# A change to a kernel

A Trainium2 kernel in Tile. Each change is traced through the code before it is run; then its result is given, and at the end why.

## The inputs

From the reference program:

~~~python
D_MODEL = 1024
BATCH = 1
SEQ = 512
DEPTH = 2
GRID_W = 64
CTX_LEN = 256
N_MIXERS = 2
N_LAYERS_A = (DEPTH + N_MIXERS - 1) // N_MIXERS
N_LAYERS_B = DEPTH // N_MIXERS
N_MOD = 6
NORM_EPS = 1e-6
CHUNK = 128
GMLP_WIDTH = 2 * D_MODEL
GMLP_GROUP_CH = 128
GMLP_GROUPS = GMLP_WIDTH // GMLP_GROUP_CH
LN_EPS = 1e-5
RWKV_HEAD = 64
RWKV_HEADS = D_MODEL // RWKV_HEAD
DECAY_LORA = 64
AAA_LORA = 64
GATE_LORA = 160
GN_EPS = 64e-5
N_DIR = 2
N_GROUPS = 4
EXPERTS_PER_GROUP = 8
N_EXPERTS = N_GROUPS * EXPERTS_PER_GROUP
EXPERT_HIDDEN = 512
TOP_K = 2
MOE_BLOCK = 128
HEAD_DIM = 64
BLOCK = 128
A_HEADS = 8
A_KV_HEADS = 2
A_WINDOW = 128
B_HEADS = 8
B_CONFIGS = ((128, 1), (512, 4), (2048, 16))
NUM_BUCKETS = 32
MAX_DISTANCE = 2048
C_HEADS = 16
C_Q_RANK = 256
C_KV_RANK = 128
C_NOPE = 64
C_ROPE = 32
C_V = 64
ROPE_THETA = 10000.0
EPS = 1e-6
A_WIDTH = A_HEADS * HEAD_DIM
A_KV_WIDTH = A_KV_HEADS * HEAD_DIM
B_WIDTH = B_HEADS * HEAD_DIM
AB_WIDTH = A_WIDTH + B_WIDTH
def setup_inputs(seed=0):
    out = dict(first_inputs(seed))
    for name, value in second_inputs(seed + 1).items():
        if name != "x":
            out[name + "_2"] = value
    return out
def setup_inputs(seed=0):
    import zlib
    import numpy as np
    out = dict(_drawn_inputs(seed))
    spreads = {}
    factors = {'ga_b_in': 4.689,
     'ga_ln_g': 3.171,
     'ga_ln_b': 8.0,
     'ga_b_out': 4.057,
     'rw_w1': 6.46,
     'rw_w2': 7.443,
     'rw_a1': 2.755,
     'rw_k_k': 2.849,
     'rw_ln_g': 2.81,
     'rw_ln_b': 8.0,
     'moe_b_grp': 4.407,
     'moe_b_exp': 7.235,
     'norm_w_2': 8.0,
     'ab_sinks_2': 8.0,
     'c_q_norm_2': 8.0,
     'c_kv_norm_2': 8.0,
     'final_norm_2': 2.817}
    for name, (base, spread) in spreads.items():
        noise = np.random.default_rng([zlib.crc32(name.encode()), seed]).standard_normal(out[name].shape)
        drawn = base * np.exp(spread * noise) if base else spread * noise
        out[name] = jnp.asarray(drawn.astype(out[name].dtype))
    for name, factor in factors.items():
        out[name] = (out[name] * factor).astype(out[name].dtype)
    return out
~~~

## The kernel

This version passes the check below. Parts that the changes do not touch are left out, as marked.

~~~python
import math
from contextlib import ExitStack
import numpy as np
import concourse.bass as bass
import concourse.tile as tile
from concourse import mybir
from concourse.masks import make_identity
F32 = mybir.dt.float32
F32R = mybir.dt.float32r
BF = mybir.dt.bfloat16
I32 = mybir.dt.int32
U32 = mybir.dt.uint32
# ... lines 13 to 18 left out
KD = D // P
# ... lines 20 to 32 left out
    K = Ctx()
    nc = tc.nc
    K.tc, K.nc, K.A, K.out, K.es = tc, nc, A, out, es
    c = es.enter_context(tc.tile_pool(name="const", bufs=1))
    K.const = c
    K.ident = c.tile([P, P], F32, name="ident")
    make_identity(nc, K.ident)
    K.nhalf = c.tile([P, 8], F32, name="nhalf")
    nc.vector.memset(K.nhalf, -0.5)
    K.dram = es.enter_context(tc.tile_pool(name="dram", bufs=1, space=DRAM))
    K.nw = 0
    K.was = ExitStack()
# ... lines 45 to 47 left out
def open_wa(K, name, n=4, raw=3, side="left"):
    K.wn = n, raw
    K.wa = K.was.enter_context(K.tc.tile_pool(name=name, bufs=1, side=side))
def half(K, src, h, n=2048, tag="wh"):
# ... lines 52 to 54 left out
def split(nc, x, hi, lo):
    nc.scalar.copy(hi, x)
# ... lines 57 to 59 left out
    def __init__(self, K, src, n=4096, pool=None):
# ... lines 61 to 81 left out
    K.x = pool.tile([P, nt, D], F32, name="xall")
# ... lines 83 to 94 left out
        self.K, self.l, self.p = K, l, p
# ... lines 96 to 108 left out
        K, l, s = self.K, self.l, self.s
# ... lines 110 to 150 left out
def bc_row(K, pool, src, n, tag, bufs=None, name=None):
# ... lines 152 to 154 left out
def mod_row(K, pool, rows, z, vec, tag, bufs=None):
    r = rows[z:z + 1, vec, :]
    return bc_row(K, pool, bass.AP(tensor=r.tensor, offset=r.offset, ap=[[0, P], [1, D]]), D, tag, bufs)
def mod_rows(K, pool, rows, vec, tag, bufs=None):
    r = rows[0:1, vec, :]
    return bc_row(K, pool, bass.AP(tensor=r.tensor, offset=r.offset, ap=[[0, P], [4 * D, 2], [1, D]]), 2 * D, tag, bufs)
def rms_T(K, pool, pp, x, t, rs, dst, tt, scale_shift, ntok=P):
# ... lines 162 to 186 left out
def rms_T2(K, pool, pp, x, rs, dst, tt, scale_shift, xn=None):
# ... lines 188 to 205 left out
def gmlp(K, ada, step, xpool):
    nc, tc, A = K.nc, K.tc, K.A
    col, rows = ada.col, ada.rows
    with tc.tile_pool(name="gm", bufs=1) as s, tc.tile_pool(name="gmt", bufs=2) as s2, \
            tc.tile_pool(name="gmp", bufs=4, space=PSUM) as p, tc.tile_pool(name="gmq", bufs=3, space=PSUM) as q:
# ... lines 211 to 215 left out
        with tc.tile_pool(name="gmh", bufs=1) as sh, ExitStack() as eu:
# ... lines 217 to 219 left out
            with tc.tile_pool(name="gmx", bufs=2) as sx:
# ... lines 221 to 283 left out
        with tc.tile_pool(name="gmo", bufs=2) as so:
            r1 = rows[0:1, GT1, :]
            for nb in range(2):
# ... lines 287 to 291 left out
                for t in range(NT):
                    vh = so.tile([P, 2, 2048], F32R, name="vh")
                    nc.scalar.copy(vh[:, 0, :], v[:, t, :])
# ... lines 295 to 302 left out
def modulated(K, xpool):
    with K.tc.tile_pool(name="ada", bufs=1) as s, K.tc.tile_pool(name="adap", bufs=1, space=PSUM) as p:
# ... lines 305 to 315 left out
def moe(K, l, nt, rows):
# ... lines 317 to 322 left out
    with tc.tile_pool(name="mo", bufs=1, side="right") as s:
# ... lines 324 to 332 left out
        with tc.tile_pool(name="mox", bufs=2) as s2, tc.tile_pool(name="mow", bufs=1) as wb, \
                tc.tile_pool(name="mop", bufs=2, space=PSUM) as p:
# ... lines 335 to 363 left out
        with tc.tile_pool(name="moc", bufs=3, side="right") as s2:
# ... lines 365 to 378 left out
def overflow(K, s, l, nt, hrow, ybuf, ov):
# ... lines 380 to 386 left out
    with tc.If(some > 0):
        with tc.tile_pool(name="ovt", bufs=2) as s2, tc.tile_pool(name="ovp", bufs=1, space=PSUM) as p:
# ... lines 389 to 394 left out
        with tc.For_i(0, NE, 1) as e:
            with tc.tile_pool(name="ovn", bufs=1) as s1:
# ... lines 397 to 399 left out
                with tc.For_i(0, n, 1) as j:
                    with tc.tile_pool(name="ovx", bufs=1) as s2, tc.tile_pool(name="ovq", bufs=2, space=PSUM) as p:
# ... lines 402 to 427 left out
            R = r2.tile([P, P], F16, name="R")
# ... lines 429 to 433 left out
def split_psum(nc, pool, ps, dst):
    nc.scalar.copy(dst[0], ps)
# ... lines 436 to 465 left out
def expert_out(K, s2, p, hT, w):
    nc = K.nc
    yo = s2.tile([P, D], F32, name="yo")
    for h in range(2):
# ... lines 470 to 472 left out
        (nc.vector.tensor_copy if h else nc.scalar.copy)(yo[:, h * 512:(h + 1) * 512], pd)
# ... lines 474 to 479 left out
def route(K, s, l, nt, rows, hrow, idx, wgt):
# ... lines 481 to 484 left out
    with tc.tile_pool(name="ro", bufs=1) as r1, tc.tile_pool(name="rt", bufs=2) as r2, \
            tc.tile_pool(name="rp", bufs=2, space=PSUM) as p:
# ... lines 487 to 509 left out
        for t in range(nt + 1):
# ... lines 511 to 519 left out
            if t > 0:
                u = t - 1
                h2T = r2.tile([P, KD, P], F32, name="h2T")
                for h in range(2):
# ... lines 524 to 526 left out
                        nc.tensor.transpose(pt[:, j, :], h2[u][:, k * P:(k + 1) * P], K.ident)
                    (nc.vector.tensor_copy if h else nc.scalar.copy)(h2T[:, 4 * h:4 * h + 4, :], pt)
                pl = p.tile([P, 36], F32, name="pl")
                for k in range(KD):
                    nc.tensor.matmul(pl, lhsT=h2T[:, k, :], rhs=wr[:, k, :], start=(k == 0), stop=(k == KD - 1))
                nc.vector.tensor_tensor(out=lg[:, u, :], in0=pl, in1=br, op=OP.add)
        nc.vector.tensor_copy(gl[:, :, 0:4], lg[:, :, 0:4])
        gm = r1.tile([P, nt, 8], F32, name="gm")
        gi = r1.tile([P, nt, 8], U32, name="gi")
        grp = r1.tile([P, nt, 1], F32, name="grp")
        for t in range(nt):
            nc.vector.max(gm[:, t, :], gl[:, t, :])
            nc.vector.max_index(gi[:, t, :], gm[:, t, :], gl[:, t, :])
        nc.vector.tensor_copy(grp, gi[:, :, 0:1])
        eg = r1.tile([P, nt, 4], F32, name="eg")
        nc.vector.tensor_tensor(out=eg, in0=lg[:, :, 0:4], in1=gm[:, :, 0:1].to_broadcast([P, nt, 4]), op=OP.subtract)
        nc.scalar.activation(eg, eg, AF.Exp)
        pg = r1.tile([P, nt, 1], F32, name="pgrp")
        nc.vector.tensor_reduce(out=pg, in_=eg, axis=mybir.AxisListType.X, op=OP.add)
        oh = r1.tile([P, nt, 4], F32, name="oh")
        nc.vector.tensor_tensor(out=oh, in0=i32_[:, None, 0:4].to_broadcast([P, nt, 4]),
                                in1=grp.to_broadcast([P, nt, 4]), op=OP.is_equal)
        el = r1.tile([P, nt, 4, EPG], F32, name="el")
        for t in range(nt):
            nc.vector.tensor_tensor(out=el[:, t], in0=lg[:, t, 4:36].rearrange("p (g j) -> p g j", j=EPG),
                                    in1=oh[:, t, :, None].to_broadcast([P, 4, EPG]), op=OP.mult)
        es = r1.tile([P, nt, EPG], F32, name="es")
        nc.vector.tensor_reduce(out=es, in_=el.rearrange("p t g j -> p t j g"), axis=mybir.AxisListType.X, op=OP.add)
        em = r1.tile([P, nt, 8], F32, name="em")
        ei = r1.tile([P, nt, 8], U32, name="ei")
        for t in range(nt):
            nc.vector.max(em[:, t, :], es[:, t, :])
            nc.vector.max_index(ei[:, t, :], em[:, t, :], es[:, t, :])
        d10 = r1.tile([P, nt, 1], F32, name="d10")
        nc.vector.tensor_tensor(out=d10, in0=em[:, :, 1:2], in1=em[:, :, 0:1], op=OP.subtract)
        nc.scalar.activation(d10, d10, AF.Exp)
        den = r1.tile([P, nt, 1], F32, name="den")
        nc.vector.scalar_tensor_tensor(den, d10, 1.0, pg, op0=OP.add, op1=OP.mult)
        nc.vector.reciprocal(wgt[:, :, 0:1], den)
        nc.vector.tensor_tensor(out=wgt[:, :, 1:2], in0=wgt[:, :, 0:1], in1=d10, op=OP.mult)
        ek = r1.tile([P, nt, 2], F32, name="ek")
        nc.vector.tensor_copy(ek, ei[:, :, 0:2])
        nc.vector.scalar_tensor_tensor(ek, grp.to_broadcast([P, nt, 2]), float(EPG), ek, op0=OP.mult, op1=OP.add)
        E = r1.tile([P, 2, nt, NE], F32, name="E")
        for k in range(2):
            nc.vector.tensor_tensor(out=E[:, k], in0=i32_[:, None, :].to_broadcast([P, nt, NE]),
                                    in1=ek[:, :, k:k + 1].to_broadcast([P, nt, NE]), op=OP.is_equal)
        Es = r1.tile([P, nt, NE], F16, name="Es")
        nc.vector.tensor_tensor(out=Es, in0=E[:, 0], in1=E[:, 1], op=OP.add)
        pr = p.tile([P, NT, NE], F32, name="pr", bufs=1)
        for t in range(nt):
            for u in range(t):
                nc.tensor.matmul(pr[:, t, :], lhsT=ones, rhs=Es[:, u, :], start=(u == 0), stop=False)
            nc.tensor.matmul(pr[:, t, :], lhsT=tri, rhs=Es[:, t, :], start=(t == 0), stop=True)
        rk = s.tile([P, 2, nt, 1], F32, name="rk")
        for k in range(2):
            tmp = r2.tile([P, nt, NE], F32, name="rtmp")
            nc.vector.tensor_tensor(out=tmp, in0=E[:, k], in1=pr[:, :nt, :], op=OP.mult)
            nc.vector.tensor_reduce(out=rk[:, k], in_=tmp, axis=mybir.AxisListType.X, op=OP.add)
        EC = s.tile([P, 2, nt, 2, NE], F16, name="EC")
        extra = s.tile([1, NE + 1], I32, name="extra")
        for k in range(2):
            for c in range(2):
                nc.vector.tensor_tensor(out=EC[:, k, :, c, :], in0=E[:, k],
                                        in1=tokid[:, c * k, :, None].to_broadcast([P, nt, NE]), op=OP.mult)
        slots(K, r2, p, nt, rk, EC, i128, idx.rearrange("p (c e) -> p c e", c=2))
        pc = p.tile([1, NE], F32, name="pc", bufs=1)
        for t in range(nt):
            nc.tensor.matmul(pc, lhsT=ones[:, 0:1], rhs=Es[:, t, :], start=(t == 0), stop=(t == nt - 1))
        cn = r1.tile([1, NE], F32, name="cn")
        nc.vector.tensor_copy(cn, pc)
        ex = r1.tile([1, NE + 1], F32, name="ex")
        nc.vector.tensor_scalar(ex[:, :NE], cn, float(P), None, op0=OP.is_gt)
        for j in range(2, nt):
            nc.vector.scalar_tensor_tensor(ex[:, :NE], cn, float(P * j), ex[:, :NE], op0=OP.is_gt, op1=OP.add)
        nc.vector.tensor_reduce(out=ex[:, NE:], in_=ex[:, :NE], axis=mybir.AxisListType.X, op=OP.max)
        nc.vector.tensor_scalar(ex[:, NE:], ex[:, NE:], 1.0, None, op0=OP.min)
        nc.vector.tensor_copy(extra, ex)
    return rk, EC, i128, extra
C = 64
# ... lines 607 to 612 stand in the diff
MU, KKC, KAC, RKC, W0C, A0C = 0, 6, 7, 8, 9, 11
def rwkv_project(K, col, per, right, pp, xpool, kD, kkD, vD):
    nc, tc, A = K.nc, K.tc, K.A
    T = NT * P
    TL = NL * P
    lx = per.tile([P, 2, 2, T], F32R, name="lxT")
    sg = per.tile([P, 2, TL], F32, name="sgT")
    cols = K.rcols
    with tc.tile_pool(name="r1", bufs=1) as sh, ExitStack() as es:
        hT = sh.tile([P, KD, T], F32, name="hT")
        with tc.tile_pool(name="rq", bufs=2, space=PSUM) as q, tc.tile_pool(name="r0", bufs=2) as s2:
            for t in range(NT):
                z = 0 if t < NL else 1
                ss = s2.tile([P, 1], F32, name="ss")
                sumsq(K, s2, K.x[:, t, :], ss)
                rs = rstd_of(K, s2, ss, 1, 1e-6, 1.0 / D)
                rms_T(K, s2, q, K.x, t, rs, hT, t, lambda k: (col[:, z, k, 0:1], col[:, z, k, 1:2]))
        xpool.close()
        xsp = right.enter_context(tc.tile_pool(name="xs", bufs=XS, side="right"))
        open_wa(K, "wa1", 2, 2, "right")
        s = es.enter_context(tc.tile_pool(name="r5", bufs=1))
        def shifted(k):
            h = hT[:, k, :]
            xx = s.tile([P, T], F32, name="xx", bufs=2)
            hl = h[:, :TL].rearrange("p (r w) -> p r w", w=64)
            xl = xx[:, :TL].rearrange("p (r w) -> p r w", w=64)
            if k < 2:
                nc.vector.tensor_tensor(out=xl[:, :, 1:], in0=hl[:, :, :-1], in1=hl[:, :, 1:], op=OP.subtract)
                nc.vector.tensor_scalar(xl[:, :, 0], hl[:, :, 0], -1.0, None, op0=OP.mult)
            elif k < 4:
                nc.vector.tensor_tensor(out=xl[:, :, :-1], in0=hl[:, :, 1:], in1=hl[:, :, :-1], op=OP.subtract)
                nc.vector.tensor_scalar(xl[:, :, 63], hl[:, :, 63], -1.0, None, op0=OP.mult)
            elif k < 6:
                nc.vector.tensor_tensor(out=xl[:, 1:, :], in0=hl[:, :-1, :], in1=hl[:, 1:, :], op=OP.subtract)
                nc.vector.tensor_scalar(xl[:, 0, :], hl[:, 0, :], -1.0, None, op0=OP.mult)
            else:
                nc.vector.tensor_tensor(out=xl[:, :-1, :], in0=hl[:, 1:, :], in1=hl[:, :-1, :], op=OP.subtract)
                nc.vector.tensor_scalar(xl[:, 7, :], hl[:, 7, :], -1.0, None, op0=OP.mult)
            if k < 4:
                nc.vector.tensor_tensor(out=xx[:, TL + 1:], in0=h[:, TL:T - 1], in1=h[:, TL + 1:], op=OP.subtract)
                nc.vector.tensor_scalar(xx[:, TL:TL + 1], h[:, TL:TL + 1], -1.0, None, op0=OP.mult)
            else:
                nc.vector.tensor_tensor(out=xx[:, TL:T - 1], in0=h[:, TL + 1:], in1=h[:, TL:T - 1], op=OP.subtract)
                nc.vector.tensor_scalar(xx[:, T - 1:], h[:, T - 1:], -1.0, None, op0=OP.mult)
            return xx
        def mix(xx, k, j, n):
            o = s.tile([P, T], F32, name="mx", bufs=4)
            nc.vector.scalar_tensor_tensor(o[:, :n], xx[:, :n], cols[:, MU + j, k:k + 1], hT[:, k, :n], op0=OP.mult, op1=OP.add)
            return o
        def halves(k, j, n):
            o = mix(shifted(k), k, j, n)
            t_ = xsp.tile([P, 2, T], F32R, name="xs")
            nc.scalar.copy(t_[:, 0, :n], o[:, :n])
            nc.vector.tensor_tensor(out=t_[:, 1, :n], in0=o[:, :n], in1=t_[:, 0, :n].bitcast(F32), op=OP.subtract)
            return t_
        def ahead(k, j, n, nxt):
            if k + XS - KD < KD:
                nxt.append(halves(k + XS - KD, j, n))
        s4 = es.enter_context(tc.tile_pool(name="r4", bufs=4))
        p = K.rp = pp.enter_context(tc.tile_pool(name="rp", bufs=6, space=PSUM))
        zero = s4.tile([P, 512], BF, name="zero", bufs=1)
        nc.vector.memset(zero, 0.0)
        bones = s4.tile([P, P], F32, name="bones", bufs=1)
        nc.vector.memset(bones, 0.0)
        for h in range(2):
            nc.vector.memset(bones[h * C:(h + 1) * C, h * C:(h + 1) * C], 1.0)
        tiny = s4.tile([P, 1], F32, name="tiny", bufs=1)
        nc.vector.memset(tiny, 1e-12)
        kh = s4.tile([P, KD], F32, name="kh", bufs=1)
        nc.vector.tensor_scalar(kh, cols[:, KKC, :], 0.5, None, op0=OP.mult)
        xv, xk, xr = [], [], []
        for c4 in range(2):
            w = W2(K, A["rw_wk"][c4])
            if c4:
                xv += [halves(k, 3, T) for k in range(XS - KD)]
            ps = [p.tile([P, 512], F32, name="ps", tag="mm") for j in range(4)]
            pr = [p.tile([P, 512], F32, name="ps", tag="mm") for j in range(2)]
            for x in pr:
                nc.tensor.matmul(x, lhsT=zero[:, :P], rhs=zero, start=True, stop=False, skip_group_check=True)
            for k in range(KD):
# ... lines 693 to 701 left out
            for j in range(4):
                c = 4 * c4 + j
                o = s4.tile([P, T], F32, name="ko")
                nc.scalar.copy(o[:, :512], ps[j])
# ... lines 706 to 717 left out
        for nb in range(2):
# ... lines 719 to 727 left out
            for t in range(NT):
                vo = s4.tile([P, T], F32, name="vo", tag="ko")[:, :512]
                (nc.vector.tensor_copy if t % 2 else nc.scalar.copy)(vo, ps[t])
                nc.scalar.dma_start(vD[t * P:(t + 1) * P, nb * 512:(nb + 1) * 512], vo)
        with tc.tile_pool(name="r3", bufs=1) as s3:
# ... lines 733 to 759 left out
            for i, x in enumerate((lw, la)):
                hi = s3.tile([P, T], F32R, name=f"lhi{i}", tag="g1" if i else "lhi")
                nc.vector.tensor_copy(hi, x)
                nc.scalar.copy(lx[:C, i, 0, :], hi[:C].bitcast(F32))
                nc.vector.tensor_copy(lx[:C, i, 1, :], hi[C:].bitcast(F32))
                nc.vector.tensor_tensor(out=x, in0=x, in1=hi.bitcast(F32), op=OP.subtract)
                nc.scalar.copy(lx[C:, i, 0, :], x[:C])
# ... lines 767 to 774 left out
def rwkv_r(K, xr, rD):
    nc, tc, A = K.nc, K.tc, K.A
    so = K.was.enter_context(tc.tile_pool(name="ro", bufs=2, side="right"))
    for c4 in range(2):
# ... lines 779 to 783 left out
        for j in range(4):
            o = so.tile([P, NL * P], F32, name="ro")
            (nc.vector.tensor_copy if j % 2 else nc.scalar.copy)(o, ps[j])
            nc.scalar.dma_start(rD[4 * c4 + j], o)
def two(a, b):
    return bass.AP(tensor=a.tensor, offset=a.offset, ap=[list(a.ap[0]), [b.offset - a.offset, 2], *[list(d) for d in a.ap[1:]]])
def rwkv_scan(K, lx, sg, xr, right, pp, rD, kD, kkD, vD, ygD):
    nc, tc, A = K.nc, K.tc, K.A
    T = NT * P
    TL = NL * P
    with tc.tile_pool(name="sc0", bufs=1) as s0, tc.tile_pool(name="sc1", bufs=1) as s1, ExitStack() as es:
        R = Ctx()
        R.s1, R.s4, R.q, R.tq, R.nq = s1, s1, K.rp, ("pn", "pn"), 2
        R.rows, R.er = ROWS0, nc.vector
        R.tags = dict(MT="ta", XR="tw", sol="tw", Vs="kT")
        R.lx, R.sg, R.rD, R.kD, R.kkD, R.vD, R.ygD = lx, sg, rD, kD, kkD, vD, ygD
        ii = s0.tile([P, C], F32, name="ii")
        nc.gpsimd.iota(ii, pattern=[[1, C]], base=0, channel_multiplier=0, allow_small_or_imprecise_dtypes=True)
        pc = s0.tile([P, 1], F32, name="pc")
        for h in range(2):
            nc.gpsimd.iota(pc[h * C:(h + 1) * C], pattern=[[0, 1]], base=0, channel_multiplier=1,
                           allow_small_or_imprecise_dtypes=True)
        R.id2 = s0.tile([P, C], F32, name="id2")
        nc.vector.tensor_scalar(R.id2, ii, pc, None, op0=OP.is_equal)
        pr = s0.tile([P, 1], F32, name="pr")
        nc.vector.tensor_scalar(pr, pc, -1.0, C - 1.0, op0=OP.mult, op1=OP.add)
        R.mR = s0.tile([P, 2, C], F32, name="mR")
        R.mL = s0.tile([P, 2, C], F32, name="mL")
        nc.vector.tensor_scalar(R.mL[:, 0], ii, pc, None, op0=OP.is_lt)
        nc.vector.tensor_scalar(R.mL[:, 1], ii, pr, None, op0=OP.is_gt)
        nc.vector.tensor_scalar(R.mR[:, 0], ii, pc, None, op0=OP.is_ge)
        nc.vector.tensor_scalar(R.mR[:C, 1], ii[:C], pr[:C], None, op0=OP.is_le)
        nc.vector.tensor_scalar(R.mR[C:, 1], ii[C:], pc[C:], None, op0=OP.is_le)
        R.mT = s0.tile([P, C], F32, name="mT")
        nc.vector.memset(R.mT, 0.0)
        for b in range(4):
            q = slice(32 * b, 32 * b + 32)
            nc.vector.tensor_scalar(R.mT[q, :32], ii[q, 32 * (b % 2):32 * (b % 2) + 32], pc[q], None, op0=OP.is_gt)
            if b % 2 == 0:
                nc.vector.memset(R.mT[q, 32:], 1.0)
        R.smask = s0.tile([P, T], BF, name="smask")
        nc.vector.memset(R.smask, 1.0)
        nc.vector.memset(R.smask.rearrange("p (c t) -> p c t", t=C)[:, :, 0], 0.0)
        R.hsel = head_sel(K, s0, "hsel")
        R.half = s0.tile([P, 6, KD], F32, name="half_c")
        cols = K.rcols
        nc.vector.tensor_scalar(R.half[:, 0:4, :], cols[:, W0C:W0C + 4, :], 0.5, None, op0=OP.mult)
        nc.vector.tensor_scalar(R.half[:, 4, :], cols[:, KAC, :], 0.5, None, op0=OP.mult)
        nc.vector.tensor_scalar(R.half[:, 5, :], cols[:, KAC, :], -0.5, 1.0, op0=OP.mult, op1=OP.add)
        R.RI, R.BK, R.AD, R.XF, R.Zx = [], [], [], [], []
        def operands(s, i):
            t = s.tile([P, 1 + 2 * NCH * 2, C], F32, name=f"BK{i}")
            nc.gpsimd.tensor_copy(t[:, 0, :], R.id2)
            R.BK.append(t)
            t = s.tile([P, 2, NCH, 2, C], F32, name=f"AD{i}")
            nc.gpsimd.memset(t, 0.0)
            R.AD.append(t)
            t = s.tile([P, 2, NCH, P], F32, name=f"XF{i}")
            nc.gpsimd.memset(t, 0.0)
            R.XF.append(t)
        def results(s, i):
            t = s.tile([P, 1 + 16, 2, C], F32, name=f"RI{i}")
            nc.gpsimd.memset(t, 0.0)
            for h in range(2):
                nc.gpsimd.tensor_copy(t[h * C:(h + 1) * C, 0, h, :], R.id2[h * C:(h + 1) * C])
            R.RI.append(t)
            t = s.tile([P, 2, 2, P], F32, name=f"Zx{i}")
            nc.vector.memset(t[C:, :, :, :C], 0.0)
            nc.vector.tensor_copy(t[C:, :, :, C:].rearrange("p a b c -> p (a b) c"), R.id2[C:, None, :].to_broadcast([C, 4, C]))
            R.Zx.append(t)
        operands(s0, 0)
        S = scan_decay(K, R, 0)
        solve(K, R, 0, S)
        rwkv_r(K, xr, rD)
        K.was.close()
        right.close()
        pp.close()
        s0 = es.enter_context(tc.tile_pool(name="sc4", bufs=1))
        R.s4, R.tags = s0, dict(MT="MT", XR="XR", sol="sol", Vs="sol")
        R.s2 = es.enter_context(tc.tile_pool(name="sc2", bufs=2))
        R.s3 = es.enter_context(tc.tile_pool(name="sc3", bufs=2))
        R.q = es.enter_context(tc.tile_pool(name="scq", bufs=1, space=PSUM))
        R.tq, R.nq = ("pp", "pq"), 1
        R.p = es.enter_context(tc.tile_pool(name="scp", bufs=1, space=PSUM))
# ... lines 868 to 883 stand in the diff
    T = NT * P
    def ch(ap_):
        return ap_.rearrange("p (c t) -> p c t", t=C)
    kT = s1.tile([P, T], F32, name="kT")
    nc.scalar.dma_start(kT, R.kD[c])
    w2 = s1.tile([P, 2, 2, P], F32, name="w2c")
    wh = s1.tile([P, 2, 2, P], F32R, name="w2h")
    wl = s1.tile([P, 2, 2, P], F32R, name="w2l")
    for i, nm in enumerate(("rw_w2", "rw_a2")):
        for h in range(2):
            nc.scalar.dma_start(w2[h * C:(h + 1) * C, i], ap(A[nm], c * P, [[D, C], [C * D, 2], [1, P]]))
    split(nc, w2, wh, wl)
# ... lines 896 to 902 stand in the diff
    S.km = km = s1.tile([P, 2, T], F32, name="km")
    L = s1.tile([P, 2, T], F32, name="L")
    S.Wt = Wt = s1.tile([P, 2, T], F32, name="Wt")
    ta = s1.tile([P, 2, T], F32, name="ta")
    for z in range(2):
        tw = s1.tile([P, T], F32, name="tw")
        for i, t_ in enumerate((tw, ta[:, z])):
            for (a, n) in ((0, 512), (512, 256)):
                ps = p.tile([P, 512], F32, name="pp", tag=R.tq[0], bufs=2)
                nc.tensor.matmul(ps[:, :n], lhsT=wh[:, i, z, :], rhs=R.lx[:, i, z, a:a + n], start=True, stop=False)
                nc.tensor.matmul(ps[:, :n], lhsT=wl[:, i, z, :], rhs=R.lx[:, i, z, a:a + n], start=False, stop=True)
                b = R.half[:, 2 * i + z, c:c + 1]
                nc.scalar.activation(t_[:, a:a + n], ps[:, :n], AF.Tanh, bias=b, scale=0.5)
        rv = (lambda t_: t_) if z == 0 else (lambda t_: t_[:, ::-1])
        nc.vector.tensor_scalar(tw, tw, EH, EH, op0=OP.mult, op1=OP.add)
        nc.vector.tensor_tensor_scan(rv(L[:, z]), R.smask, rv(tw), 0.0, OP.mult, OP.add)
        nc.scalar.activation(Wt[:, z], L[:, z], AF.Exp)
        nc.scalar.activation(L[:, z], L[:, z], AF.Exp, scale=-1.0)
        nc.scalar.activation(km[:, z], ta[:, z], AF.Identity, scale=R.half[:, 4, c:c + 1], bias=R.half[:, 5, c:c + 1])
        nc.gpsimd.tensor_tensor(out=km[:, z], in0=km[:, z], in1=kT, op=OP.mult)
        nc.vector.scalar_tensor_tensor(ta[:, z], ta[:, z], 1.0, kkh, op0=OP.add, op1=OP.mult)
    for z in range(2):
        rv = (lambda t_: t_) if z == 0 else (lambda t_: t_[:, :, ::-1])
        kc, wc, iw = rv(ch(kkh)), rv(ch(Wt[:, z])), ch(L[:, z])
        nc.vector.scalar_tensor_tensor(BK[:, z, :, 0, :], rv(ch(ta[:, z])), -2.0, rv(iw), op0=OP.mult, op1=OP.mult)
        for h in range(2):
            hs = slice(h * C, (h + 1) * C)
            nc.vector.tensor_tensor(out=AD[hs, z, :, h, 1:], in0=kc[hs, :, 1:], in1=wc[hs, :, :C - 1], op=OP.mult)
            nc.scalar.copy(AD[hs, z, :, h, 0], kc[hs, :, 0])
            nc.scalar.copy(S.WL[:, z, :, h], wc[hs, :, C - 1])
        nc.gpsimd.tensor_tensor(out=BK[:, z, :, 1, :], in0=ch(km[:, z]), in1=iw, op=OP.mult)
    S.MT = MT = R.s4.tile([P, C, 32], F32, name="MT", tag=R.tags["MT"])
    nc.gpsimd.memset(MT[:, :, 2 * NCH:], 0.0)
    for a in range(0, NCH, 4):
        ps = p.tile([P, 4, 2, C], F32, name="pp", tag=R.tq[0], bufs=2)
        for i in range(4):
            for b in range(4):
                z, g = divmod(b, 2)
                t = AD[:, z, a + i]
                t = two(t[:, :, 32 * g:32 * g + 32], t[:, :, 32 - 32 * g:64 - 32 * g]).rearrange("p g h t -> p h g t")
                nc.tensor.matmul(ps[32 * b:32 * b + 32, i], lhsT=BK[:, z, a + i, 0, 32 * g:32 * g + 32], rhs=t,
                                 start=True, stop=True, tile_position=(0, 32 * b))
        nc.vector.tensor_tensor(out=MT[:, :, 2 * a:2 * a + 8].rearrange("p t b -> p b t"), in0=ps.rearrange("p c h t -> p (c h) t"),
                                in1=R.mT[:, None, :].to_broadcast([P, 8, C]), op=OP.mult)
    return S
def scan_r(K, R, c, S):
# ... lines 949 to 955 stand in the diff
    for z in range(2):
        for h in range(2):
            hs = slice(h * C, (h + 1) * C)
            R.er.tensor_tensor(out=RH[hs, z, :, h, :], in0=rT.rearrange("p (c t) -> p c t", t=C)[hs],
                                    in1=S.Wt[:, z].rearrange("p (c t) -> p c t", t=C)[hs, :8, :], op=OP.mult)
    bsum = S.km[:, 0, :TL]
    R.er.tensor_tensor(out=bsum, in0=S.km[:, 0, :TL], in1=S.km[:, 1, :TL], op=OP.add)
    nc.vector.scalar_tensor_tensor(bsum, rT, K.rcols[:, RKC, c:c + 1], bsum, op0=OP.mult, op1=OP.mult)
    pb = p.tile([P, 512], F32, name="pb", tag=R.tq[1], bufs=R.nq)
    for t in range(NL):
        nc.tensor.matmul(pb[:, 2 * t:2 * t + 2], lhsT=bsum[:, t * P:(t + 1) * P], rhs=R.hsel, start=True, stop=True)
    S.bon = s2.tile([P, NL, 2], F32, name="bon")
# ... lines 968 to 974 stand in the diff
    def flat(t_):
        return t_.rearrange("p a b -> p (a b)")
    M = s1.tile([P, 32, 32], F32, name="Mx", tag="MX")
    nc.vector.transpose(flat(M), flat(MT[:, :32]))
    M = M.rearrange("p t s -> p s t")
    X = s1.tile([P, 32, 32], F32, name="Xx")
    nc.gpsimd.memset(flat(X), 0.0)
    nc.gpsimd.memset(flat(X)[:, 0:1024:33], 1.0)
    for e, r0, r1, nm in ((nc.vector, 0, R.rows, "sol"), (nc.gpsimd, R.rows, 31, "sop")):
        for u in range(r0, 31):
            n, m = min(u + 1, r1) - r0, 31 - u
            tmp = (s1 if r0 else R.s4).tile([P, 128 if r0 else 256], F32, name=nm, tag=R.tags.get(nm, nm))
            tv = tmp[:, :n * m].rearrange("p (a b) -> p a b", b=m)
            e.tensor_tensor(out=tv, in0=X[:, r0:r0 + n, u:u + 1].to_broadcast([P, n, m]),
                            in1=M[:, u:u + 1, u + 1:].to_broadcast([P, n, m]), op=OP.mult)
            e.tensor_tensor(out=X[:, r0:r0 + n, u + 1:], in0=X[:, r0:r0 + n, u + 1:], in1=tv, op=OP.add)
    XL = s1.tile([P, 32, 32], F32, name="XL", tag="MX")
    XR = R.s4.tile([P, 32, 32], F32, name="XR", tag=R.tags["XR"])
    nc.vector.transpose(flat(XR), flat(X))
    nc.vector.transpose(XL, X.rearrange("p r t -> p t r"))
    XLh = XL[:, :, :2 * NCH].rearrange("p t (c h) -> p h c t", h=2)
# ... lines 996 to 1002 stand in the diff
        for j in range(NCH):
            for z in range(2):
                nc.tensor.matmul(pv[q(2 * z + 1), j, :], lhsT=MT[q(2 * z), 32:, 2 * j + h], rhs=XR[q(2 * z), :, 2 * j + h],
                                 start=True, stop=True)
        for z in range(2):
            (nc.vector.tensor_copy if z else nc.scalar.copy)(V[q(2 * z + 1), h], pv[q(2 * z + 1)])
    for h in range(2):
        px = p.tile([P, NCH, 32], F32, name="px", tag=R.tq[1], bufs=R.nq)
        for j in range(NCH):
            for z in range(2):
                nc.tensor.matmul(px[q(2 * z), j, :], lhsT=V[q(2 * z + 1), h, j, :], rhs=XL[q(2 * z + 1), :, 2 * j + h],
                                 start=True, stop=True)
        for z in range(2):
            (nc.vector.tensor_copy if z else nc.scalar.copy)(XF[q(2 * h), z, :, q(2 * h + 1)], px[q(2 * z)])
def scan_chain(K, R, c, S):
    nc = K.nc
    s2, s3, p = R.s2, R.s3, R.p
    TL = NL * P
    BKI, BK, RI, RH, AD, XF, WL = S.BKI, S.BK, S.RI, S.RH, S.AD, S.XF, S.WL
    S.Y = Y = s2.tile([P, NL, P], F32, name="Y", bufs=1)
    v0 = R.vD[0:1, c * P:(c + 1) * P]
    def vsrc(tok, dims):
        return bass.AP(tensor=v0.tensor, offset=v0.offset + tok * D, ap=dims)
    S.vsrc = vsrc
    def new_sv(g):
        t_ = s3.tile([P, 2, SVN, P], F32, name="SV", bufs=2)
        for z, j in ((0, (SVN * g + 8) % NCH), (1, NCH - SVN - SVN * g)):
            nc.sync.dma_start(t_[C:, z], vsrc(j * C, [[D, C], [C * D, SVN], [1, P]]))
        return t_
    SV = new_sv(0)
    nc.gpsimd.memset(SV[:C, 0, 0], 0.0)
    nc.gpsimd.memset(SV[:C, 1, SVN - 1], 0.0)
    for i in range(NCH):
        lat = i >= 4
        nq = P if lat else C
        sl = ((i + 8) % NCH, NCH - 1 - i)
        vs = (i % SVN, SVN - 1 - i % SVN)
        pa = p.tile([P, 2, P], F32, name="pA")
        for z in range(2):
            nc.tensor.matmul(pa[:, z, :], lhsT=AD[:, z, sl[z]].rearrange("p h t -> p (h t)"),
                             rhs=two(BKI[:, 0, :], BK[:, z, sl[z], 1, :]), start=True, stop=True)
        SC2 = s3.tile([P, 2, P], F32, name="SC2")
        nc.scalar.copy(SC2[:, :, :C], pa[:, :, :C])
        nc.vector.tensor_tensor(out=SC2[:, :, C:], in0=pa[:, :, C:], in1=R.mL, op=OP.mult)
        ps = p.tile([P, 2, 2, 2, C], F32, name="pS")
        for z in range(2):
            rhs = two(RI[:, 0], RH[:, z, sl[z]]) if lat else RI[:, 0]
            nc.tensor.matmul(ps[:, z] if lat else ps[:, z, 0], lhsT=BK[:, z, sl[z]].rearrange("p o t -> p (o t)"),
                             rhs=rhs, start=True, stop=True)
        SCB = s3.tile([P, 2, 2, 2, C], F32, name="SCB")
        nc.scalar.copy(SCB[:, :, 0], ps[:, :, 0])
        if lat:
            nc.vector.tensor_tensor(out=SCB[:, :, 1], in0=ps[:, :, 1],
                                    in1=R.mR[:, :, None, :].to_broadcast([P, 2, 2, C]), op=OP.mult)
        pz = p.tile([P, 2, P], F32, name="pz")
        for z in range(2):
            nc.tensor.matmul(pz[:, z, :], lhsT=XF[:, z, sl[z], :], rhs=SC2[:, z, :], start=True, stop=True)
        Zx = R.Zx[i % 2]
        for h in range(2):
            nc.scalar.copy(Zx[:C, h], pz[h * C:(h + 1) * C])
        pg = p.tile([P, 2, 2, P], F32, name="pG")
        for h in range(2):
            for z in range(2):
                nc.tensor.matmul(pg[:, h, z, :nq], lhsT=Zx[:, h, z, :], rhs=SCB[:, z, :2 if lat else 1, h, :], start=True, stop=True)
        G = s3.tile([P, 2, 2, P], F32, name="G")
        nc.vector.tensor_tensor(out=G[:C, :, :, :C].rearrange("p h z t -> p (h z) t"),
                                in0=pg[:C, :, :, :C].rearrange("p h z t -> p (h z) t"),
                                in1=R.id2[:C, None, :].to_broadcast([C, 4, C]), op=OP.add)
        if lat:
            for h in range(2):
                hs = slice(h * C, (h + 1) * C)
                nc.vector.tensor_tensor(out=G[:C, h, :, C:], in0=pg[:C, h, :, C:],
                                        in1=two(RH[hs, 0, sl[0], h], RH[hs, 1, sl[1], h]), op=OP.add)
        nc.scalar.copy(G[C:, :, :, :nq], pg[C:, :, :, :nq])
        py = p.tile([P, 2, P], F32, name="pY")
        for z in range(2):
            for h in range(2):
                nc.tensor.matmul(py[:nq, z, h * C:(h + 1) * C], lhsT=G[:, h, z, :nq],
                                 rhs=SV[:, z, vs[z], h * C:(h + 1) * C], start=True, stop=True)
        if i + 1 < NCH:
# ... lines 1083 to 1087 left out
        if lat:
            for z in range(2):
                j = sl[z]
                o = Y[(j % 2) * C:(j % 2 + 1) * C, j // 2, :]
                if (z == 0) == (j < 4):
                    nc.scalar.copy(o, py[C:, z, :])
                else:
                    nc.vector.tensor_tensor(out=o, in0=py[C:, z, :], in1=o, op=OP.add)
def scan_finish(K, R, c, S):
# ... lines 1097 to 1107 left out
    nc.scalar.copy(gate, pgt)
# ... lines 1109 to 1135 left out
    nc.scalar.copy(yg, pt.rearrange("p t q -> p (t q)"))
    nc.sync.dma_start(R.ygD[c], yg)
def rwkv_out(K, xp, xD, ygD, rows):
    nc, tc, A = K.nc, K.tc, K.A
    load_x(K, xp, xD, NL)
    with tc.tile_pool(name="wo1", bufs=1) as s, tc.tile_pool(name="wo2", bufs=3) as s2, \
            tc.tile_pool(name="wop", bufs=4, space=PSUM) as p:
# ... lines 1143 to 1159 left out
def rwkv(K, col, rows, xpool, xp_next):
# ... lines 1161 to 1171 left out
    with tc.tile_pool(name="rper", bufs=1) as per, ExitStack() as right, ExitStack() as pp:
        K.rcols = per.tile([P, 13, KD], F32, name="rcols")
# ... lines 1174 to 1204 left out
    K.nc.vector.scalar_tensor_tensor(out, x, rs, g, op0=OP.mult, op1=OP.mult)
def norm_hT(K, s, gcol):
    tc = K.tc
    hT = s.tile([P, 2, KD, NL * P], F32R, name="hT")
    with tc.tile_pool(name="nh", bufs=2) as s2, tc.tile_pool(name="nhp", bufs=2, space=PSUM) as q:
# ... lines 1210 to 1217 left out
def early(K):
    nc, tc, A = K.nc, K.tc, K.A
    K.csD = K.dram.tile([P, NL, 2, 16], F32, name="csD")
    with tc.tile_pool(name="an", bufs=1) as sa:
# ... lines 1222 to 1225 left out
    K.taD = K.dram.tile([P, 4096], F32, name="taD")
    K.t4D = K.dram.tile([P, 1024], F32, name="t4D")
    with tc.tile_pool(name="bb", bufs=1) as b1, tc.tile_pool(name="bp", bufs=2, space=PSUM) as p:
# ... lines 1229 to 1255 left out
def swa(K):
# ... lines 1257 to 1259 left out
    with tc.tile_pool(name="sw", bufs=1) as s:
# ... lines 1261 to 1264 left out
        with tc.tile_pool(name="sh", bufs=1) as sh:
# ... lines 1266 to 1272 left out
            with tc.tile_pool(name="s2", bufs=2) as s2, tc.tile_pool(name="sp", bufs=2, space=PSUM) as p:
# ... lines 1274 to 1277 left out
                S = swa_scores(K, R, order[0])
                for i, j in enumerate(order):
                    nxt = swa_scores(K, R, order[i + 1]) if i < 7 else None
                    swa_out(K, R, j, S)
                    S = nxt
        with tc.tile_pool(name="so", bufs=1) as so, tc.tile_pool(name="op", bufs=4, space=PSUM) as p:
# ... lines 1284 to 1291 left out
def swa_keys(K, ps, dst):
    nc = K.nc
    for h in range(2):
        x = ps[h * C:(h + 1) * C]
        for u in range(2):
            d = dst[u * C:(u + 1) * C, h]
            nc.scalar.copy(d[:, 0], x)
            nc.vector.tensor_tensor(out=d[:, 1], in0=x, in1=d[:, 0].bitcast(F32), op=OP.subtract)
def swa_kv(K, R):
# ... lines 1301 to 1304 left out
    nc.scalar.copy(vT, projT(K, R, w, P, 256))
# ... lines 1306 to 1319 left out
    nc.scalar.dma_start(R.vb[1], bass.AP(tensor=v0.tensor, offset=v0.offset, ap=[[4 * 512, P], [512, 4], [1, 512]]))
def swa_scores(K, R, j):
    nc, A, s, p = K.nc, K.A, R.s, R.p
    TL = NL * P
    S = Ctx()
    B = j >= 4
    if B or j % 2 == 0:
        R.wq = W2(K, A["ab_w_q"][j - 2 if B else j // 2], 2048)
# ... lines 1328 to 1341 left out
    S.e = e = s.tile([P, 3, 2, 4, P], F32, name="e")
# ... lines 1343 to 1373 left out
    S.wt = wt = s.tile([P, nu, 2], F32, name="wt", tag="wtB" if B else "wtA")
# ... lines 1375 to 1406 left out
def swa_out(K, R, j, S):
# ... lines 1408 to 1411 left out
        R.wz = W2(K, K.A["ab_w_z"][j // 2], 2048)
# ... lines 1413 to 1419 left out
    for u in range(8 if B else 4):
# ... lines 1421 to 1432 left out
        (nc.vector.tensor_copy if n % 2 else nc.scalar.copy)(PT[:, :2 * nk], pt[:, :2 * nk])
# ... lines 1434 to 1487 left out
def mla(K):
    nc, tc, A = K.nc, K.tc, K.A
    TL = NL * P
    with tc.tile_pool(name="ml", bufs=1) as s:
        R = Ctx()
        R.s = s
        gc = s.tile([P, KD], F32, name="gc")
        nc.scalar.dma_start(gc, A["norm_w_col"][1])
        R.zs = s.tile([P, KD, TL], F32, name="zs")
        R.kp = s.tile([96, TL], F32, name="kp")
        R.mk = s.tile([P, TL], F32, name="mk")
# ... lines 1499 to 1501 left out
        K.cs = s.tile([P, NL, 2, 16], F32, name="cs")
        nc.scalar.dma_start(K.cs, K.csD)
        R.qn = s.tile([P, 3], F32, name="qn")
        nc.scalar.dma_start(R.qn, A["c_norm_col"])
        R.cT = s.tile([P, 2, 3, TL], F32R, name="cT", tag="e", bufs=2)
        with tc.tile_pool(name="m1", bufs=1) as s1:
            mla_in(K, R, norm_hT(K, s1, gc))
        with tc.tile_pool(name="m4", bufs=1) as s1:
# ... lines 1510 to 1513 left out
            with tc.tile_pool(name="a2", bufs=2) as s2, tc.tile_pool(name="ap", bufs=2, space=PSUM) as p:
                S = mla_scores(K, R, s2, p, 0)
                for j in range(8):
                    nxt = mla_scores(K, R, s2, p, j + 1) if j < 7 else None
                    mla_out(K, R, s2, p, j, S)
                    S = nxt
        with tc.tile_pool(name="so", bufs=1) as so, tc.tile_pool(name="zp", bufs=4, space=PSUM) as p:
# ... lines 1521 to 1523 left out
def mla_in(K, R, hs):
    nc, tc, A = K.nc, K.tc, K.A
    with tc.tile_pool(name="m2", bufs=2) as s2, \
            tc.tile_pool(name="mp", bufs=4, space=PSUM) as p, tc.tile_pool(name="mq", bufs=2, space=PSUM) as q:
# ... lines 1528 to 1560 left out
def mla_qkv(K, R):
# ... lines 1562 to 1566 left out
    with tc.tile_pool(name="m3", bufs=1) as s2, \
            tc.tile_pool(name="mp2", bufs=4, space=PSUM) as p, tc.tile_pool(name="mq2", bufs=2, space=PSUM) as q:
        wk = W2(K, A["c_w_kvb"], 2048)
        wq = [W2(K, A["c_w_qb"][k], 1536) for k in range(2)]
        for h in range(0, 16, 4):
            (nc.vector.tensor_copy if h % 8 else nc.scalar.copy)(k96[64:96, h:h + 4, :], R.kp[64:96, None, :].to_broadcast([32, 4, TL]))
        for t in range(NL):
            ts = slice(t * P, (t + 1) * P)
            qt = s2.tile([P, 1536], F32, name="qt")
            for nb in range(3):
# ... lines 1577 to 1579 left out
                (nc.vector.tensor_copy if nb % 2 else nc.scalar.copy)(qt[:, nb * 512:(nb + 1) * 512], ps)
# ... lines 1581 to 1583 left out
            for h2 in range(2 * t, 2 * t + 2):
# ... lines 1585 to 1587 left out
                nc.scalar.copy(k96[:C, 2 * h2 + 1, :], ps[C:])
            for nb in range(2):
                ps = p.tile([P, 512], F32, name="ps", tag="mm")
                mm3(nc, ps, c2(2, ts), wk(D + nb * 512, 512), True, True)
                nc.scalar.copy(v[:, t, nb * 512:(nb + 1) * 512], ps)
            for g in range(4):
# ... lines 1594 to 1597 left out
                (nc.vector.tensor_copy if g % 2 else nc.scalar.copy)(q96[:, 4 * g:4 * g + 4, ts], pt[:96])
# ... lines 1599 to 1622 left out
def mla_out(K, R, s2, p, j, e):
# ... lines 1624 to 1626 left out
    for b in range(NL):
        for i0 in range(0, b + 1, 2):
# ... lines 1629 to 1636 left out
            (nc.vector.tensor_copy if n % 2 else nc.scalar.copy)(PT[:, :2 * ni], pt[:, :2 * ni])
# ... lines 1638 to 1643 left out
def final_norm(K, g, dst=None):
    nc, tc = K.nc, K.tc
    with tc.tile_pool(name="fn", bufs=2) as s2:
# ... lines 1647 to 1720 left out
        K = setup(es, tc, A, out)
# ... lines 1722 to 1734 left out
def kernel(**inputs):
# ... lines 1736 to 1745 left out
    return r.results[0]["out_0"]
~~~

## The check

Each version is built for the chip and then run in the instruction-level simulator with its race detector on. The run must end, and the outputs must be finite and agree with the reference within bounds. A version can fail by a data race, a semaphore race, a deadlock, NaN or inf, wrong values, a read of memory that it has not written, or a refusal by the build. The simulator fills memory that was never written with NaN and refuses most reads of bytes that still belong to an earlier tile. Tile gives a tile its slot at its first write; tiles of one tag take their slots in the order in which the code first writes them, while other ready work may be reordered; a deadlock over slots is found when the kernel is built.

## Change 1, to the kernel above

~~~diff
--- before.py
+++ after.py
@@ -607,6 +607,7 @@
 NCH = 12
 ROWS = 10
 SVN = 2
+NB = 2
 ROWS0 = 13
 XS = 9
 EH = -0.5 * math.exp(-0.5)
@@ -868,16 +869,20 @@
         results(s0, 0)
         scan_r(K, R, 0, S)
         R.rows, R.er = ROWS, nc.gpsimd
-        operands(s0, 1)
-        results(s0, 1)
+        for i in range(1, NB):
+            operands(s0, i)
+            results(s0, i)
+        nxt = scan_decay(K, R, 1)
         for c in range(KD):
+            scan_chain(K, R, c, S)
             if c + 1 < KD:
-                nxt = scan_decay(K, R, c + 1)
                 solve(K, R, c + 1, nxt)
+            if c + 1 < KD:
                 scan_r(K, R, c + 1, nxt)
-            scan_chain(K, R, c, S)
             scan_finish(K, R, c, S)
-            S = nxt
+            if c + 2 < KD:
+                nn = scan_decay(K, R, c + 2)
+            S, nxt = nxt, nn
 def scan_decay(K, R, c):
     nc, A = K.nc, K.A
     s1, p = R.s1, R.q
@@ -896,7 +901,7 @@
     kkh = s1.tile([P, T], F32, name="kkh")
     nc.scalar.dma_start(kkh, R.kkD[c])
     S = Ctx()
-    S.BKI, S.AD = R.BK[c % 2], R.AD[c % 2]
+    S.BKI, S.AD = R.BK[c % NB], R.AD[c % NB]
     S.BK = BK = S.BKI[:, 1:, :].rearrange("p (z c o) t -> p z c o t", z=2, o=2)
     AD = S.AD
     S.WL = s1.tile([C, 2, NCH, 2], F32, name="WL", bufs=2)
@@ -949,7 +954,7 @@
     nc = K.nc
     s1, s2, p = R.s4, R.s2, R.q
     TL = NL * P
-    S.RI = R.RI[c % 2]
+    S.RI = R.RI[c % NB]
     S.RH = RH = S.RI[:, 1:].rearrange("p (z c) h t -> p z c h t", z=2)
     rT = s1.tile([P, TL], F32, name="rT")
     nc.scalar.dma_start(rT, R.rD[c])
@@ -968,7 +973,7 @@
     nc.vector.tensor_copy(S.bon, pb[:, :8].rearrange("p (t h) -> p t h", h=2))
 def solve(K, R, c, S):
     nc, s1, p = K.nc, R.s1, R.q
-    S.XF = XF = R.XF[c % 2]
+    S.XF = XF = R.XF[c % NB]
     MT = S.MT
     def q(b):
         return slice(32 * b, 32 * b + 32)
@@ -996,7 +1001,7 @@
     for z in range(2):
         for h in range(2):
             for g in range(2):
-                nc.scalar.copy(XF[q(2 * h + g), z, :, q(2 * h + g)], XLh[q(2 * z + g), h])
+                nc.vector.tensor_copy(XF[q(2 * h + g), z, :, q(2 * h + g)], XLh[q(2 * z + g), h])
     V = R.s4.tile([P, 2, NCH, 32], F32, name="Vs", tag=R.tags["Vs"])
     for h in range(2):
         pv = p.tile([P, NCH, 32], F32, name="pv", tag=R.tq[1], bufs=R.nq)
~~~

### Trace

1. The diff in order.
 - Hunk 1 adds the constant `NB = 2`.
 - Hunk 2 builds buffer sets for `range(1, NB)`, moves `scan_decay(K, R, 1)` before the loop, and reorders the body to chain(c), solve(c+1), scan_r(c+1), finish(c), decay(c+2). `S, nxt = nxt, nn` rotates the contexts.
 - Hunks 3 to 5 replace `c % 2` by `c % NB` for BK/AD, RI and XF.
 - Hunk 6 moves the diagonal XF copies from ScalarE to VectorE. The operands are 32-partition SBUF slices of `XL` and `XF`.
 - No tile shape, pool, tag or `bufs` changes.

2. `NB`: is the name defined and not hidden? It stands at module level beside `NCH`, `ROWS` and `SVN`. The printed scan functions assign no local `NB`. `range(1, 2)` gives i = 1 only, so `operands(s0, 1)` and `results(s0, 1)` run once, as before. `R.BK`, `R.AD`, `R.XF`, `R.RI` and `R.Zx` each have two entries, and `c % NB` equals `c % 2`. `R.Zx[i % 2]` in the chain still finds both entries. SBUF use does not grow.

3. Contexts, first trip. Before the loop, S is context 0. It has `BKI`, `AD`, `WL`, `km`, `Wt` and `MT` from decay(0), `XF` from solve(0), and `RI`, `RH`, `bon` from scan_r(0). `scan_chain` unpacks `S.BKI, S.BK, S.RI, S.RH, S.AD, S.XF, S.WL`, and all are set. `nxt` is context 1 from decay(1). At c = 0, solve(1) sets its XF and scan_r(1) its RI and RH, finish(0) follows, then `nn` is context 2. The rotation gives S = 1, nxt = 2.

4. Contexts, middle and last. At c = 3, chain(3) uses S = 3, solve(4) and scan_r(4) use nxt = 4, and decay(5) makes `nn`. At c = 5, decay(7) runs because 7 < 8, and the rotation gives S = 6, nxt = 7. At c = 6, solve(7) and scan_r(7) run; `c + 2 < KD` is 8 < 8, false, so `nn` stays context 7, and S = 7, nxt = 7. At c = 7, chain(7) and finish(7) use S = 7, and both guards are false. No stale context is used, and `nn` is bound at c = 0 before its first use.

5. Does decay(c+2) overwrite operands that chain(c) still reads? It writes `R.BK[c % 2]` and `R.AD[c % 2]`, the very tiles chain(c) reads as `lhsT=AD[:, z, sl[z]]` and `BK[:, z, sl[z]]`. The chain comes first in the code, so these are write-after-read pairs that Tile tracks, and the writes wait. Chain(c+1) then uses the other parity, already filled by decay(c+1). Decay(1), hoisted, writes parity 1 only, after `operands(s0, 1)` has done the memsets and the `id2` copy. The zero blocks in AD lie at the other head's columns, which decay never writes, so they survive.

6. Single-slot tiles of `s1`: km, Wt, L, ta, kT, kkh. Decay(c+2) first writes km and Wt anew. The printed later readers of km(c+1) and Wt(c+1) are in scan_r(c+1): `in1=S.Wt[...]` and `bsum = S.km[:, 0, :TL]`. Scan_r(c+1) is earlier in the same trip. For the hoisted decay(1), scan_r(0) precedes it. So each old tile's last printed access comes before its successor's first write; neither a slot cycle nor a read of a replaced tile results. Most of `scan_finish` is left out, but finish(c) followed decay(c+1) before as well, so its place relative to these tiles is no less favourable now.

7. `S.WL` has `bufs=2`. Allocations go 0, 1, 2, so WL(2) takes the slot of WL(0). WL(0)'s reader, chain(0), runs before decay(2); its use lies in omitted lines, but those are inside the chain. At c = 3, WL(5) follows chain(3) and displaces WL(3), while WL(4) stays live. Two slots suffice.

8. `MT` has one slot of tag `MT` in `sc4`. Decay(1) runs after `R.s4` and `R.tags` are switched, so MT(1) lands there; MT(0) lived under tag `ta` in `s1`. Decay(1)'s `ta` needs that slot back, and solve(0), the last reader of MT(0), is before it. MT(c+1) is read by the transpose and the `pv` matmuls of solve(c+1), then decay(c+2) writes the next. The slot can always come free.

9. Solve now follows chain. XF[(c+1) % 2] was last read by chain(c-1), one trip earlier, while chain(c) reads the other parity. RI follows the same pattern: scan_r(c+1) writes `R.RI[(c+1) % NB]` and chain(c) reads `R.RI[c % NB]`. The identity row `RI[:, 0]` is not rewritten. `bon` comes from `sc2`, two slots: bon(c+1) before finish(c) leaves bon(c) alive. `Y` has one slot: chain(c+1) writes it after finish(c) of the previous trip.

10. PSUM. `pp` has two slots for decay, `pq` one for pv, px and pb; the chain has its own pool `scp`. Each tile in `pq` is evacuated within its own function, so none is held open over the reorder. Decay(c+2)'s matmul groups start with `start=True` in fresh tiles. The PSUM page of the Trainium skill says first_mm clears bits over a whole bank per quadrant; concurrent live tiles have separate banks, so chain groups are not touched. No bank is added.

11. Hunk 6, legality. Input `XLh[q(2 * z + g), h]` is [32, 12, 32]: `XL[:, :, :24]` rearranged, steps 2 and 32. Output `XF[q(2 * h + g), z, :, q(2 * h + g)]` is [32, 12, 32]. Both are F32 in SBUF, with one tensor input. Quadrants differ between input and output, for example z = 1, h = 0, g = 0: 64 to 0. Could that hang VectorE? The VectorE page's hang rule needs an instruction with two SBUF tensor inputs in different quadrants; a copy has one, so it is not that instruction, and its own differing input and output quadrants at most get it held. Input and output are distinct tiles, so the split over two ports that the same page describes has no overlap to spoil.

12. Same hunk, neighbours. The VectorE page warns that a same-engine read-after-write needs a wait. The `XL` transpose just before and these copies are inside Tile's tracking, with no critical section, so the dependency is recorded. The off-diagonal copies, `XF[q(2 * h), z, :, q(2 * h + 1)]`, hit other columns. Values are exact F32 copies.

13. DRAM: `rD` was written by `rwkv_r` before any scan_r; `kD`, `kkD` and `vD` are only read here, and `ygD[c]` is indexed by c. Moving decay changes only when the reads happen.

14. Weighing: no fault was found. The riskiest new access is decay(c+2) writing `R.BK[c % NB]` and `R.AD[c % NB]`, closed by `scan_chain(K, R, c, S)` standing earlier in the trip. The remaining doubt is in the omitted body of `scan_finish`. The forecast is that it will pass.

Verdict before the run: it passes the check (chance of passing: 92 in 100).

### Result

The version passed the check.

## Why change 1 passed

A near version produced NaN or inf:

~~~text
NonfiniteError: pY_13127 has 158 nonfinite elements, 0.96435546875%
~~~

From that version to this one:

~~~diff
--- before.py
+++ after.py
@@ -875,12 +875,12 @@
         nxt = scan_decay(K, R, 1)
         for c in range(KD):
+            scan_chain(K, R, c, S)
             if c + 1 < KD:
                 solve(K, R, c + 1, nxt)
             if c + 1 < KD:
                 scan_r(K, R, c + 1, nxt)
+            scan_finish(K, R, c, S)
             if c + 2 < KD:
                 nn = scan_decay(K, R, c + 2)
-            scan_chain(K, R, c, S)
-            scan_finish(K, R, c, S)
             S, nxt = nxt, nn
 def scan_decay(K, R, c):
~~~

Rule, from the code: with `NB = 2`, context c+2 shares `R.BK[c % NB]` and `R.AD[c % NB]` with context c, and Tile orders conflicting accesses to a tile as the code writes them. `scan_decay(K, R, c + 2)` therefore has to stand after `scan_chain(K, R, c, S)`. Here it does: the chain opens the trip and decay closes it, so the decay writes wait for the chain's reads, and `nxt` uses the other parity.

The near version differs only in placing chain and finish after decay. There chain(0) reads BK and AD rewritten for context 2, beside `XF` and `RI` of context 0; this recurs for c = 0 to 5. These are persistent tiles, so an overwrite in program order is a legal dependency. It raises neither a race nor a stale-tile refusal; only values go wrong. The message, `pY_13127 has 158 nonfinite elements`, names the output of the chain's last printed matmuls. Likely the mismatched XF and AD make the state grow through `SV` until it overflows; the message names neither that pair nor the trip.

In the kernel before change 1, decay(c+1) wrote the opposite parity from chain(c), so the chain could stand after it.

The trace in hindsight. Step 5 decided it: decay(c+2) writes the tiles chain(c) reads, and the chain stands first. The near version's failure confirms that this was the place to look. Steps 3 and 4, the rotation through contexts 5, 6 and 7 and the bound `nn`, recount correctly, as do the `WL` slots in step 7 and the quadrants 64 and 0 in step 11. Steps 6, 7 and 14 rest partly on left-out lines of `scan_finish` and the chain; the pass settles those doubts for the simulator. A run on a chip: not run.

To carry over. When a software-pipelined loop prepares context c+2 in buffers indexed modulo 2, check that the preparation stands after the last reader of context c, since dependency tracking keeps the written order and cannot tell that the order is wrong.
